# A change to a kernel

A Trainium2 kernel in raw Bass. Each change is traced through the code before it is run; then its result is given, and at the end why.

## The inputs

From the reference program:

~~~python
D_MODEL = 2048
BATCH = 1
SEQ = 256
DEPTH = 1
D_MIX = D_MODEL
D_SSM = D_MIX // 2
D_ATTN = D_MIX - D_SSM
HEAD_DIM = 64
N_HEADS = D_ATTN // HEAD_DIM
SSM_GROUP = 16
N_SSM_GROUPS = D_SSM // SSM_GROUP
SSM_STATE = 64
DILATIONS = ((128, 1), (512, 4), (2048, 16))
D_FF = ((8 * D_MODEL // 3 + 127) // 128) * 128
DT_MIN = 0.001
DT_MAX = 0.1
EPS = 1e-6
NEG_INF = -1e30
_first_inputs = first_inputs
_narrow_inputs = first_inputs
GRID_W = 64
CTX_LEN = 256
NH_A = 8
DK_A = 128
DV_A = 256
QK_A = NH_A * DK_A
V_A = NH_A * DV_A
CONV_W = 3
CHUNK = 64
M_INIT = -1e30
NH_B = 16
NKV_B = 4
HD_B = 128
Q_B = NH_B * HD_B
KV_B = NKV_B * HD_B
ROT_HALF = HD_B // 2
ROPE_THETA = 10000.0
Q_BLOCK = 128
ALPHA = (2 * DEPTH) ** 0.25
BETA = (8 * DEPTH) ** -0.25
KV_WIDTHS = (2 * QK_A, V_A, 4 * NH_A, KV_B, KV_B)
N_KV = 2 * QK_A + V_A + 4 * NH_A + 2 * KV_B
OUT_WIDTHS = (V_A, V_A, Q_B, Q_B, 2 * D_MODEL)
N_IN = N_KV + 2 * V_A + 2 * Q_B + 2 * D_MODEL
_drawn_inputs = setup_inputs
def setup_inputs(seed=0):
    out = dict(first_inputs(seed))
    for name, value in second_inputs(seed + 1).items():
        if name != "x":
            out[name + "_2"] = value
    return out
def setup_inputs(seed=0):
    import zlib
    import numpy as np
    out = dict(_drawn_inputs(seed))
    spreads = {}
    factors = {}
    for name, (base, spread) in spreads.items():
        noise = np.random.default_rng([zlib.crc32(name.encode()), seed]).standard_normal(out[name].shape)
        drawn = base * np.exp(spread * noise) if base else spread * noise
        out[name] = __import__('jax').numpy.asarray(drawn.astype(out[name].dtype))
    for name, factor in factors.items():
        out[name] = (out[name] * factor).astype(out[name].dtype)
    return out
~~~

## The kernel

This version passes the check below. Parts that the changes do not touch are left out, as marked.

~~~python
from contextlib import ExitStack
import numpy as np
import concourse.bass as bass
from concourse import mybir
F32 = mybir.dt.float32
F32R = mybir.dt.float32r
ALU = mybir.AluOpType
ACT = mybir.ActivationFunctionType
X_AXIS = mybir.AxisListType.X
P = 128
SEQ = 256
D = 2048
KT = D // P
D_FF = 5504
FT = D_FF // P
BLK = 512
HALF = D // 2
# ... lines 18 to 22 left out
EPS = 1e-6
SLOTS = 4
LEAD = 4
# ... lines 26 to 29 left out
NH_B, NKV_B, HD_B = 16, 4, 128
GRID_W = 64
ALPHA = 2.0 ** 0.25
GATE0 = 2 * NH_A * DK_A + NH_A * DV_A
KB0 = GATE0 + 4 * NH_A
JOBS = [("ffn1", None, None), ("w_u", 8, 2), ("w_qkv", 8, 6), ("glu", 4, 2), ("w_out", 8, 4), ("ffn2", None, None),
# ... lines 36 to 40 left out
def plan():
    chunk, pair, where = 0, 0, {}
    for name, nch, nb in JOBS:
# ... lines 44 to 48 left out
AT = plan()
TOTAL_CHUNKS = AT["end"][0]
class Steps:
    def __init__(self, eng, sem):
        self.eng, self.sem, self.n = eng, sem, 0
    def did(self, ins):
        self.n += 1
        ins.then_inc(self.sem, 1)
        return self.n
    def settle(self):
        self.eng.wait_ge(self.sem, self.n)
def build(nc, A, out):
    ctx = ExitStack()
    with ctx:
        def sem(name):
            return ctx.enter_context(nc.semaphore(name))
        top = [16512]
        def at(name, shape, dt=F32, offset=None):
            size = 4 * int(np.prod(shape[1:]))
            if offset is None:
                offset = top[0]
                top[0] += -(-size // 32) * 32
            assert offset + size <= 229344, (name, offset, size)
            return nc.alloc_sbuf_tensor_at(name, shape, dt, offset=offset)
# ... lines 73 to 79 left out
        resid = at("resid", [P, 2, D])
# ... lines 81 to 86 left out
        w_raw = at("w_raw", [P, SLOTS, 2 * BLK])
        w_hi = at("w_hi", [P, SLOTS, 2 * BLK], F32R)
        w_lo = at("w_lo", [P, SLOTS, 2 * BLK], F32R)
# ... lines 90 to 95 left out
        row_stats = at("row_stats", [P, 2, 4, 6])
        token_norm = at("token_norm", [P, 16])
        row_mv = token_norm[:, 0:4].rearrange("p (h v) -> p h v", h=2)
        norm_mean, norm_root, rstd, row_sq = (token_norm[:, 4 + 2 * n:6 + 2 * n] for n in range(4))
# ... lines 100 to 104 left out
        stage0 = top[0]
        r = Region(stage0)
# ... lines 107 to 110 left out
        ctx_nat = at("ctx_nat", [P, D], offset=r.o - 4 * 4 * BLK)
        ctx_tmp = at("ctx_tmp", [P, 4, P], offset=stage0_dscale)
        cx_stats = at("cx_stats", [P, 4, 6], offset=stage0_dscale)
        fin_row = at("fin_row", [P, D], offset=r.o - 4 * 4 * BLK)
        top_ffn = r.o
        acc = ctx.enter_context(nc.psum_tensor("acc", [P, 2, 2, BLK], F32))
        pst = ctx.enter_context(nc.psum_tensor("pst", [P, 4, BLK], F32))
        w_raw_ready = [sem(f"w_raw_ready{s}") for s in range(SLOTS)]
        w_hi_done, w_lo_done, w_used = sem("w_hi_done"), sem("w_lo_done"), sem("w_used")
        fetched = [sem("fetched_a"), sem("fetched_b")]
        consts_ready = sem("consts_ready")
        x_ready = [sem(f"x_ready{q}") for q in range(4)]
        tt_turned, tt_hi, tt_lo, pst_evac = sem("tt_turned"), sem("tt_hi"), sem("tt_lo"), sem("pst_evac")
        cn_mean, cn_root, cn_rstd = sem("cn_mean"), sem("cn_root"), sem("cn_rstd")
        dve_steps = sem("dve_steps")
        nt_square, nt_mean, nt_root, nt_diag = sem("nt_square"), sem("nt_mean"), sem("nt_root"), sem("nt_diag")
        nt_turned, nt_hi, nt_lo = sem("nt_turned"), sem("nt_hi"), sem("nt_lo")
        g_turned, g_hi_done, g_lo_done = sem("g_turned"), sem("g_hi_done"), sem("g_lo_done")
        c_loaded, c_silu = sem("c_loaded"), sem("c_silu")
        mod_ready = [sem("mod_ready0"), sem("mod_ready1")]
        mod_used, mod_copied, mod_picked, mod_added, mod_done = (
            sem("mod_" + n) for n in ("used", "copied", "picked", "added", "done"))
# ... lines 133 to 139 stand in the diff
            c = s if c is None else c
            if not isinstance(c, int) or c >= SLOTS:
# ... lines 142 to 161 stand in the diff
                c = None if i is None else i * k + s
                if eng is nc_act:
                    round_chunk(eng, s, c, None if i is None else i * (k // SLOTS) + s // SLOTS)
                else:
                    rest_chunk(eng, s, c)
        nc_act, nc_dve = nc.scalar, nc.vector
        def block_product(pe, s0, c0, hi, lo, par, nch, pair, between=None, turning=None, n=BLK, halves=False, first_k=0):
            pe.wait_ge(fetched[par], pair + 1)
            for j in range(nch):
                if turning is not None:
                    turning.before_chunk(j)
                pe.wait_ge(w_lo_done, c0 + j + 1)
                slot = (s0 + j) % SLOTS
                for kk in range(2):
                    k = 2 * j + kk
                    wh = w_hi[:, slot, kk * n:(kk + 1) * n]
                    wl = w_lo[:, slot, kk * n:(kk + 1) * n]
                    for h in range(2):
                        kx = (k + first_k) % (2 * nch)
                        xh, xl = hi[:, kx, h * P:(h + 1) * P], lo[:, kx, h * P:(h + 1) * P]
                        o = acc[:, par, h, 0:n]
                        pe.matmul(o, xh, wh, start=k == 0, stop=False)
                        pe.matmul(o, xh, wl, start=False, stop=False)
                        mm = pe.matmul(o, xl, wh, start=False, stop=k == 2 * nch - 1)
                    if halves and kk == 0:
                        between()
# ... lines 188 to 193 stand in the diff
        dscale_of["att"] = dscale_att
        def plan_turn(name, n, normed):
            turns[name] = (turn_count[0], turn_count[1], n, normed)
            turn_count[0] += n
            turn_count[1] += int(normed)
        for name, n, normed in (("att", 8, True), ("ssm", 8, True),
                                ("ha", 16, False), ("ob", 16, False), ("merge", 16, False)):
            plan_turn(name, n, normed)
        def norm_squares_act(act, src, junk):
            for h in range(2):
                act.activation(junk[:, h, :], src[:, h, :], ACT.Square,
                               accum_out=stat[:, h:h + 1]).then_inc(nt_square, 1)
        def norm_root_act(act, name):
            act.wait_ge(nt_mean, turns[name][1] + 1)
            act.activation(stat[:, 4:6], stat[:, 2:4], ACT.Sqrt).then_inc(nt_root, 1)
# ... lines 209 to 211 left out
        def norm_mean_dve(dve, name, width=D):
            dve.wait_ge(nt_square, 2 * (turns[name][1] + 1))
            dve.tensor_scalar(stat[:, 2:4], stat[:, 0:2], 1.0 / width, EPS, ALU.mult, ALU.add).then_inc(nt_mean, 1)
        def norm_diag_dve(dve, name):
            dve.wait_ge(nt_root, turns[name][1] + 1)
            steps.did(dve.reciprocal(stat[:, 6:8], stat[:, 4:6]))
# ... lines 218 to 221 left out
        def norm_dve(dve, name, width=D):
            norm_mean_dve(dve, name, width)
            norm_diag_dve(dve, name)
        def turn_act(act, name, gain=None, dst=0, bias=None, tiles=None):
            t0, _, n, _ = turns[name]
            for k in tiles or range(n):
                act.wait_ge(nt_turned, t0 + k + 1)
                o, i = operands(name)[0][:, dst + k, :], pst[:, (t0 + k) % 4, 0:SEQ]
                if bias is not None:
                    ins = act.activation(o, i, ACT.Identity, scale=gain[:, k:k + 1], bias=bias[:, k:k + 1])
                elif gain is not None:
                    ins = act.activation(o, i, ACT.Copy, scale=gain[:, k:k + 1])
                else:
                    ins = act.activation(o, i, ACT.Copy)
                ins.then_inc(nt_hi, 1)
        def turn_dve(dve, name, gain=None, dst=0, bias=None, tmp=None, tiles=None):
            t0, _, n, _ = turns[name]
            for k in tiles or range(n):
                dve.wait_ge(nt_hi, t0 + k + 1)
                o, i = operands(name)[1][:, dst + k, :], pst[:, (t0 + k) % 4, 0:SEQ]
                hi = operands(name)[0][:, dst + k, :].bitcast(F32)
# ... lines 243 to 354 left out
        def rows_mean_dve(dve, use):
# ... lines 356 to 361 left out
            dve.scalar_tensor_tensor(out=norm_mean, in0=row_mv[:, :, 1], scalar=EPS, in1=row_sq,
                                     op0=ALU.add, op1=ALU.add).then_inc(cn_mean, 1)
        def rows_root_act(act, use):
            act.wait_ge(cn_mean, use + 1)
            act.activation(norm_root, norm_mean, ACT.Sqrt).then_inc(cn_root, 1)
        def rows_rstd_dve(dve, use):
            dve.wait_ge(cn_root, use + 1)
            dve.reciprocal(rstd, norm_root).then_inc(cn_rstd, 1)
        class RowsFirst:
            def __init__(self, pe, use, loaded=None, ahead=0):
                self.pe, self.use, self.loaded, self.ahead = pe, use, loaded, ahead
            def before_chunk(self, j):
                for p in range(2 * j, 2 * j + 2) if j < 2 else (4, 5) if j == 2 else (6, 7) if j == 4 else ():
# ... lines 375 to 378 left out
                    if self.ahead and p % 2 == 0:
                        self.pe.wait_ge(fetched[1 - p // 2 % 2], AT["ffn2"][1] + 1)
# ... lines 381 to 384 left out
        class RowsAhead:
            def __init__(self, pe):
                self.pe, self.n = pe, 0
            def __call__(self):
                p = self.n - 26
                self.n += 1
                if 0 <= p < LEAD:
                    self.pe.wait_ge(fetched[1 - p // 2], AT["w_out"][1] + 2)
# ... lines 393 to 440 left out
        NB = 11
        LAST = D_FF - (NB - 1) * BLK
# ... lines 443 to 473 left out
        def mod_copy_act(act, blk):
            act.wait_ge(mod_used, blk * 8 + 8)
            act.activation(mod_nat[:], pst[:, 2, 0:SEQ], ACT.Copy).then_inc(mod_copied, 1)
# ... lines 477 to 500 left out
        def ffn_sp(sp, name, w_gate, w_up, w_down, between=None):
# ... lines 502 to 518 left out
        def hi_tiles(act, n_use, b):
            act.wait_ge(g_turned, b + (NB * n_use + 1))
            act.activation(g_hi[:, tiles_of(b), :], turned_tiles[:, 0:width(b) // P, :], ACT.Copy).then_inc(g_hi_done, 1)
        def lo_tiles(dve, n_use, b):
            dve.wait_ge(g_hi_done, b + (NB * n_use + 1))
            dve.tensor_tensor(g_lo[:, tiles_of(b), :], turned_tiles[:, 0:width(b) // P, :],
                              g_hi[:, tiles_of(b), :].bitcast(F32), ALU.subtract).then_inc(g_lo_done, 1)
        def turn_gated(pe, n_use, b, p):
            pe.wait_ge(fetched[1], p + 2)
# ... lines 528 to 533 left out
        def ffn_act(act, name, n_use):
            def it(b, s, c, p, i, blk):
# ... lines 536 to 543 left out
                act.wait_ge(w_used, c + 8)
                act.wait_ge(fetched[1], p + 1)
                for h in range(2):
                    ins = act.activation(silu_gate[:, h, 0:n], acc[:, 0, h, 0:n], ACT.Silu, scale=rstd[:, h:h + 1])
                ins.then_inc(fetched[0], 1)
# ... lines 549 to 560 left out
        def ffn_dve(dve, name, n_use, loaded=None):
            b0 = NB * n_use
            def it(b, s, c, p, i, blk):
# ... lines 564 to 572 left out
                dve.wait_ge(w_used, c + 16)
                dve.wait_ge(fetched[0], p + 2)
# ... lines 575 to 579 left out
                ins.then_inc(fetched[1], 1)
# ... lines 581 to 604 left out
        def down_evacuated(eng, q, p, n_use):
            if q % 2:
                eng.wait_ge(pst_evac, 2 * n_use + (q + 1) // 2)
            else:
                eng.wait_ge(fetched[q // 2], p + NB + 2)
# ... lines 610 to 613 left out
        def cx_turn_pe(pe, h, g, p0):
# ... lines 615 to 617 left out
            if n == 0:
                pe.wait_ge(fetched[0], p0 + NB + 2)
# ... lines 620 to 627 left out
        def cx_step_act(act, q, j):
            if (q, j) in CX_ROOT:
                act.wait_ge(cn_mean, CX_ROOT.index((q, j)) + 4)
                act.activation(norm_root[:, 0:1], norm_mean[:, 0:1], ACT.Sqrt).then_inc(cn_root, 1)
# ... lines 632 to 640 left out
        def cx_step_dve(dve, q, j):
            if q and j == LEAD + 1:
                dve.wait_ge(*((pst_evac, 2 + q // 2) if q % 2 == 0 else (fetched[q // 2], AT["ffn2"][1] + NB + 2)))
                rows_stats_dve(dve, q - 1)
            if (q, j) in CX_STATS:
# ... lines 646 to 651 left out
                dve.tensor_scalar(norm_mean[:, 0:1], row_mv[:, 0, 1:2], EPS, None, ALU.add).then_inc(cn_mean, 1)
            if (q, j) in CX_NORM:
                dve.wait_ge(cn_root, CX_NORM.index((q, j)) + 4)
                steps.did(dve.reciprocal(rstd[:, 0:1], norm_root[:, 0:1]))
                steps.settle()
                dve.tensor_scalar(ctx_nat[:], ctx_nat[:], row_mv[:, 0, 0:1], rstd[:, 0:1],
                                  ALU.subtract, ALU.mult).then_inc(cx_ready, 1)
            for h, g in cx_evacuations(q, j):
# ... lines 660 to 665 left out
                dve.tensor_tensor(act_lo[:, 4 * g:4 * g + 4, h * P:(h + 1) * P], ctx_tmp[:],
                                  act_hi[:, 4 * g:4 * g + 4, h * P:(h + 1) * P].bitcast(F32), ALU.subtract).then_inc(cx_lo, 1)
                dve.wait_ge(cx_lo, 4 * h + g + 1)
        def down_pe(pe, name, n_use, chained):
# ... lines 670 to 672 left out
            for q in range(4):
                if q % 2 == 0:
                    pe.wait_ge(fetched[q // 2], p0 + NB + 1)
                for j in range(DOWN_CHUNKS):
# ... lines 677 to 694 left out
                    pe.wait_ge(w_lo_done, s1 + DOWN_CHUNKS * q + j + 1)
                    slot = (s1 + DOWN_CHUNKS * q + j) % SLOTS
                    for k in range(2 * j, min(2 * j + 2, FT)):
                        wh = w_hi[:, slot, (k % 2) * BLK:(k % 2 + 1) * BLK]
                        wl = w_lo[:, slot, (k % 2) * BLK:(k % 2 + 1) * BLK]
# ... lines 700 to 705 left out
                    mm.then_inc(w_used, 1)
# ... lines 707 to 721 left out
        def down_dve(dve, name, n_use, chained):
            s0, p0 = AT[name]
            s1 = s0 + 16 * NB
            if chained:
                mod_scale_dve(dve)
                dve.wait_ge(sp_ready, 2)
                dve.reciprocal(pr(T1), pr(DEN)).then_inc(sp_recip, 1)
            for q in range(4):
                for j in range(LEAD, DOWN_CHUNKS + LEAD):
# ... lines 731 to 735 left out
                    elif q:
                        if j in (TURN_AT + LEAD, TURN_AT + LEAD + 1):
                            rows_lo_dve(dve, 1, 2 * q - 2 + j - TURN_AT - LEAD)
                        elif j == TURN_AT + LEAD + 2:
# ... lines 740 to 742 left out
                dve.wait_ge(w_used, s1 + DOWN_CHUNKS * (q + 1))
                o = resid[:, :, q * BLK:(q + 1) * BLK]
                ins = dve.scalar_tensor_tensor(out=o, in0=down_banks[q], scalar=0.5, in1=o,
                                               op0=ALU.mult, op1=ALU.add)
                ins.then_inc(pst_evac if q % 2 else fetched[q // 2], 1)
                if chained:
                    dve.wait_ge(*((pst_evac, (q + 1) // 2) if q % 2 else (fetched[q // 2], p0 + NB + 2)))
        def job(name):
            nch, nb = next((n, b) for j, n, b in JOBS if j == name)
            return AT[name] + (nch, nb)
        def pairs(eng, name, body, unrolled=False, peeled=0):
            s0, p0, nch, nb = job(name)
            if nb == 2 or unrolled or name == JOBS[-1][0]:
                for i in range(nb // 2):
                    s = s0 + 2 * nch * i
                    body(i, s, s, p0 + i)
            else:
                for i in range(peeled):
                    body(i, s0 + 2 * nch * i, s0 + 2 * nch * i, p0 + i)
                with eng.Fori(peeled, nb // 2) as i:
                    body(i, s0, i * (2 * nch) + s0, i + p0)
        def stream_sp(sp, name, w, col0, first_k=0):
            nch = job(name)[2]
            def body(i, s, c, p):
                for m in range(2):
                    for j in range(nch):
                        load_chunk(sp, s + nch * m + j, cols(w, (2 * j + first_k) % (2 * nch), (i * 2 + m) * BLK + col0),
                                   c + nch * m + j)
            pairs(sp, name, body, unrolled=bool(first_k))
        def stream_pe(pe, name, between=None, turning=None, halves=False, operand=None, flip=0, first_k=0):
            nch = job(name)[2]
# ... lines 774 to 779 stand in the diff
        def stream_split(eng, name, fetch=None, between=None, unrolled=False, after=None, late=None):
            nch = job(name)[2]
            waiting = []
            def fetch_waiting():
                for c, args in waiting:
                    eng.wait_ge(w_used, c)
                    fetch(*args)
                del waiting[:]
            def body(i, s, c, p):
                for m in range(2):
                    if late is not None:
                        for j in range(nch):
                            between()
                            if j == late:
                                fetch_waiting()
                            split_ahead(eng, s + nch * m, 2 * nch, None, nch, j + LEAD, j + LEAD + 1)
                        waiting.append((c + nch * (m + 1), (m, i * 2 + m, p)))
                        continue
                    if after is not None:
                        for j in range(nch):
                            split_ahead(eng, s + nch * m, 2 * nch, None, nch, j + LEAD, j + LEAD + 1)
                            after(eng, nch * m + j + LEAD)
                    elif between is None:
                        split_ahead(eng, s + nch * m, 2 * nch, None if isinstance(i, int) else i, nch)
                    else:
# ... lines 805 to 811 stand in the diff
            fetch_waiting()
        def spread(step, eng, steps, *names, skip=0, parts=1, early=None, tail=0):
            chunks = sum(job(name)[2] * job(name)[3] for name in names) * parts - skip - tail
            state = [-skip, 0]
            def between():
                if early is not None:
                    early(eng, state[0] + skip)
                state[0] += 1
                while state[1] < min(state[0] * steps // chunks, steps):
                    step(eng, state[1])
                    state[1] += 1
            return between
        r = Region(stage0)
        prj = r("prj", [P, 2, 3 * HALF])
        q_nat, k_nat, v_nat = (prj[:, :, n * HALF:(n + 1) * HALF] for n in range(3))
        att = q_nat
        turn_tmp = at("turn_tmp", [P, ST, FRAME // 2], offset=stage0 + 4 * 4 * HALF)
        u_t = r("u_t", [P, 8, SEQ])
        glu_in = at("glu_in", [P, 2, HALF], offset=r.o - 4 * 2 * HALF)
# ... lines 831 to 834 left out
        u_nat = at("u_nat", [P, 2, HALF], offset=r.o)
# ... lines 836 to 838 left out
        bs_re, bs_im = (at(n, [P, ST, 32], offset=stage0 + 4 * 2 * FT * SEQ + 4 * ST * 32 * k)
                        for k, n in enumerate(("bs_re", "bs_im")))
        cl_re0, cl_im0 = (at(n, [P, ST, 32], offset=16512 + 4 * 2 * D + 4 * KT * SEQ * k + 4 * 12 * SEQ)
                          for k, n in enumerate(("cl_re0", "cl_im0")))
        b_re0, b_im0 = (at(n, [P, 8, P], offset=16512 + 4 * 2 * D + 4 * KT * SEQ * k + 4 * 8 * SEQ)
                        for k, n in enumerate(("b_re0", "b_im0")))
# ... lines 845 to 848 left out
        mod_ring = [[at(f"mod_ring{u}{v}", [P, 2 * BLK], offset=o) for v, o in enumerate(offsets)]
                    for u, offsets in enumerate(((r.o, r.o + 4 * 2 * BLK), (top_ffn, mod_ring_top)))]
# ... lines 851 to 871 left out
        at_scores, at_max, at_probs, at_turned, at_copied, at_out, at_fetched = (
            sem("at_" + n) for n in ("scores", "max", "probs", "turned", "copied", "out", "fetched"))
# ... lines 874 to 878 left out
        def fetch_prj(act, dst):
            def fetch(m, blk, p):
# ... lines 881 to 883 left out
                ins.then_inc(fetched[m], 1)
# ... lines 885 to 887 left out
        def turn_qku_pe(pe, first, last, after):
            for m in range(2):
                pe.wait_ge(fetched[m], AT[after][1] + 1)
# ... lines 891 to 899 left out
        def turn_qku_fetch(eng, par, first, last, copy):
            for n, (dst, src, col, t) in enumerate(TQ):
                if n % 2 == par and first <= n < last:
# ... lines 903 to 907 left out
                    copy(o, i).then_inc(tq_fetched[par], 1)
# ... lines 909 to 913 left out
        def attention1_step_pe(pe, s):
            if s == 0:
                for par in range(2):
                    pe.wait_ge(y_stored[par], 2)
# ... lines 918 to 944 left out
        def attention1_step_act(act, s):
# ... lines 946 to 956 left out
            if 0 <= n < N_HEADS1:
# ... lines 958 to 960 left out
                act.activation(probs_t[:, n % 2, :], pst[:, 2 + n % 2, 0:3 * P], ACT.Copy).then_inc(at_copied, 1)
# ... lines 962 to 998 left out
        def ssm_params_pool(pool, steps):
            M, A_, S = ALU.mult, ALU.add, ALU.subtract
# ... lines 1001 to 1038 left out
            pool.tensor_tensor(pr(DEN), pr(DEN), pr(T1), A_).then_inc(sp_ready, 1)
# ... lines 1040 to 1113 left out
        def state_b_turn_pe(pe, part, p0):
            if part:
                pe.wait_ge(bs_stored, 2)
            else:
                pe.wait_ge(fetched[1], p0 + NB + 1)
# ... lines 1119 to 1122 left out
        def state_b_store_act(act, part):
            act.wait_ge(bs_turned, part + 1)
            for v in range(2):
                act.activation((bs_re, bs_im)[part][:, 16 * v:16 * v + 16, :],
                               acc[:, 1, v, :].rearrange("p (t o) -> p t o", t=16), ACT.Copy).then_inc(bs_stored, 1)
# ... lines 1128 to 1152 left out
        def lam_c_copy_act(act):
            act.wait_ge(lam_c, 1)
            act.wait_ge(w_used, AT["w_u"][0])
            act.activation(cl_re[:], cl_re0[:], ACT.Copy).then_inc(lam_c_done, 1)
            act.activation(cl_im[:], cl_im0[:], ACT.Copy).then_inc(lam_c_done, 1)
# ... lines 1158 to 1168 left out
        def lam_b_store_act(act, half):
            act.wait_ge(lam_b_turned, half + 1)
            for part, b in enumerate((lb_re, lb_im)):
                act.activation(b[:, 4 * half:4 * half + 4, :], pst[:, 2 + part, :].rearrange("p (c s) -> p c s", c=4),
                               ACT.Copy).then_inc(lam_b_stored, 1)
        def ssm_tables_pool(pool, steps):
            M, A_, S = ALU.mult, ALU.add, ALU.subtract
# ... lines 1176 to 1232 left out
        def ssm_half_pe(pe, n):
            i = n // 2
            if n == 0:
                for par in range(2):
                    pe.wait_ge(tq_fetched[par], 2)
# ... lines 1238 to 1267 left out
        def ssm_step_dve(dve, i):
            M, A_, S = ALU.mult, ALU.add, ALU.subtract
# ... lines 1270 to 1294 left out
        def ssm_steps_pool(pool, steps):
            M, A_, S = ALU.mult, ALU.add, ALU.subtract
# ... lines 1297 to 1312 left out
        def y_hi_act(act, n):
            act.activation(act_hi[:, 2 * n:2 * n + 2, :], u_t[:, 2 * n:2 * n + 2, :], ACT.Copy).then_inc(y_hi, 1)
        def y_lo_dve(dve, n):
            dve.wait_ge(y_hi, n + 1)
            dve.tensor_tensor(act_lo[:, 2 * n:2 * n + 2, :], u_t[:, 2 * n:2 * n + 2, :],
                              act_hi[:, 2 * n:2 * n + 2, :].bitcast(F32), ALU.subtract).then_inc(y_lo, 1)
        def y_turn_pe(pe):
            for par in range(2):
                pe.wait_ge(tq_fetched[par], 6)
# ... lines 1322 to 1327 left out
        def y_store(eng, par, copy):
            for h in range(2):
                eng.wait_ge(y_turned, 2 * par + h + 1)
                copy(ssm_y[:, h, par * BLK:(par + 1) * BLK], pst[:, 2 * par + h, :]).then_inc(y_stored[par], 1)
        def glu_pe(pe):
            s0, p0 = AT["glu"]
            for m in range(2):
                pe.wait_ge(fetched[m], p0 + 1)
            for m in range(2):
                if m:
                    pe.wait_ge(fetched[1], p0 + 2)
                for j in range(4):
                    if m == 0:
                        pe.wait_ge(y_lo, j + 1)
                    pe.wait_ge(w_lo_done, s0 + 4 * m + j + 1)
                    slot = (s0 + 4 * m + j) % SLOTS
                    for kk in range(2):
                        k = 2 * j + kk
                        wh, wl = w_hi[:, slot, kk * BLK:(kk + 1) * BLK], w_lo[:, slot, kk * BLK:(kk + 1) * BLK]
                        for h in range(2):
                            xh, xl = act_hi[:, k, h * P:(h + 1) * P], act_lo[:, k, h * P:(h + 1) * P]
# ... lines 1349 to 1352 left out
                    mm.then_inc(w_used, 1)
# ... lines 1354 to 1366 left out
        def glu_dve(dve):
            s0 = AT["glu"][0]
            for j in range(8):
                for s in range(ATT1_FIRST[j], ATT1_FIRST[j + 1]):
                    attention1_step_dve(dve, s)
                    if s == ATT1_FIRST[3]:
                        dve.wait_ge(w_used, s0 + 4)
# ... lines 1374 to 1381 left out
            dve.wait_ge(w_used, s0 + 8)
            glu_bias_dve(dve, 1)
        def glu_bias_dve(dve, m):
            dve.wait_ge(row_ready, 16)
            cs = slice(m * BLK, (m + 1) * BLK)
            dve.tensor_tensor(glu_in[:, :, cs], acc[:, 0, :, :],
                              row_bglu[:, cs].unsqueeze(1).broadcast_to([P, 2, BLK]), ALU.add).then_inc(fetched[1 - m], 1)
        def glu_sigmoid_act(act, m):
            act.wait_ge(fetched[1 - m], AT["w_out"][1] + 1)
            o = glu_in[:, :, m * BLK:(m + 1) * BLK]
            act.activation(o, o, ACT.Sigmoid).then_inc(glu_sig, 1)
        def glu_product_dve(dve, m):
            dve.wait_ge(glu_sig, m + 1)
            for par in range(2):
                dve.wait_ge(y_stored[par], 2)
# ... lines 1397 to 1404 left out
        def fetch_residual(dve):
            def fetch(m, blk, p):
# ... lines 1407 to 1410 left out
                dve.tensor_tensor(o, acc[:, 1 - m, :, :], o, ALU.add).then_inc(fetched[1 - m], 1)
# ... lines 1412 to 1435 left out
        area3 = r.o
        ha = r("ha", [P, 2, D])
# ... lines 1438 to 1441 left out
        ck_nat, ckb_nat, conv_acc_c = r("ck_nat", [P, 2, HALF]), r("ckb_nat", [P, 2, BLK]), r("conv_acc_c", [P, 4, SEQ])
        assert r.o <= area2
        cen, qk_nat = at("cen", [P, 2, D], offset=stage0), at("qk_nat", [P, 2, D], offset=area3)
        ux_t = at("ux_t", [P, KT, SEQ], offset=area3)
# ... lines 1446 to 1460 left out
        den = stat[:, 60:64].rearrange("p (a b) -> p a b", a=2)
        qb_nat, sg_a = at("qb_nat", [P, 2, D], offset=area1), at("sg_a", [P, 2, D], offset=area1)
        qb_t, sg_b = at("qb_t", [P, NH_B, SEQ], offset=area2), at("sg_b", [P, 2, D], offset=area2)
        ob = at("ob", [P, 2, D], offset=area4)
        r = Region(area5 + 4 * 2 * NKV_B * HD_B)
        rope_tmp = r("rope_tmp", [P, NH_B, 2, 32])
        hn = r("hn", [P, 3, 2 * NH_B])
        row2 = r("row2", [P, 3, 2 * NH_B])
        hn_keys = r("hn_keys", [P, 3, 2 * NKV_B])
        assert r.o <= top2
        probs2 = at("probs2", [P, 2, BLK], offset=area5)
# ... lines 1472 to 1477 stand in the diff
        gate_row, diag_g, ones_full = r("gate_row", [P, D]), r("diag_g", [P, 4, P]), r("ones_full", [P, P])
        assert r.o <= top2
        b2_consts, fin_loaded, mask_loaded, ln_loaded = (
            sem(n) for n in ("b2_consts", "fin_loaded", "mask_loaded", "ln_loaded"))
        ux_ready, ux_turned, ux_stored, ux_hi, ux_lo = (sem("ux_" + n) for n in ("ready", "turned", "stored", "hi", "lo"))
        gt_sel = sem("gt_sel")
        gt_prod, gt_pre, gt_ln, gt_rows, gt_exp_in, gt_exp, gt_w, gt_cols, gt_done = (
            sem("gt_" + n) for n in ("prod", "pre", "ln", "rows", "exp_in", "exp", "w", "cols", "done"))
        cv_turned, cv_acc, cv_silu = sem("cv_turned"), sem("cv_acc"), sem("cv_silu")
        ones_set = sem("ones_set")
        ks_turned, ks_scaled, ks_prod, ks_done = (sem("ks_" + n) for n in ("turned", "scaled", "prod", "done"))
# ... lines 1489 to 1495 left out
        a2_scores, a2_max, a2_probs, a2_turned, a2_out, a2_fetched = (
            sem("a2_" + n) for n in ("scores", "max", "probs", "turned", "out", "fetched"))
        a2_copied = sem("a2_copied")
        gr_diag, gr_row, gr_done = sem("gr_diag"), sem("gr_row"), sem("gr_done")
        end_done = sem("end_done")
        hr_sq, hr_ms, hr_root = (sem("hr_" + n) for n in ("sq", "ms", "root"))
        M_, A_, S_ = ALU.mult, ALU.add, ALU.subtract
        CK_STEPS = 8
        def ck_step_act(act, s):
            if s in (1, 5):
                act.wait_ge(cn_mean, 6 + s // 4)
                act.activation(norm_root, norm_mean, ACT.Sqrt).then_inc(cn_root, 1)
        def ck_step_dve(dve, s):
# ... lines 1509 to 1512 left out
            elif s == 2:
                dve.wait_ge(cn_root, 6)
                steps.did(dve.reciprocal(rstd, norm_root))
# ... lines 1516 to 1524 left out
            if s == 4:
# ... lines 1526 to 1529 left out
                dve.tensor_scalar(norm_mean, row_mv[:, :, 1], EPS, None, A_).then_inc(cn_mean, 1)
            elif s == 6:
                dve.wait_ge(cn_root, 7)
                steps.did(dve.reciprocal(rstd, norm_root))
                steps.settle()
            if s in (6, 7):
                h = s - 6
                dve.tensor_scalar(cen[:, h, :], resid[:, h, :], row_mv[:, h, 0:1], rstd[:, h:h + 1], S_, M_).then_inc(ux_ready, 1)
# ... lines 1538 to 1570 left out
        def ux_hi_act(act, p):
            if p < UX_PAIRS:
                act.activation(act_hi[:, 2 * p:2 * p + 2, :], ux_t[:, 2 * p:2 * p + 2, :], ACT.Copy).then_inc(ux_hi, 1)
        def ux_lo_dve(dve, p):
            if p < UX_PAIRS:
                dve.wait_ge(ux_hi, p + 1)
                dve.tensor_tensor(act_lo[:, 2 * p:2 * p + 2, :], ux_t[:, 2 * p:2 * p + 2, :],
                                  act_hi[:, 2 * p:2 * p + 2, :].bitcast(F32), S_).then_inc(ux_lo, 1)
# ... lines 1579 to 1628 left out
        def gates_dve_pre(dve, n_use):
            dve.wait_ge(gt_prod, 4 * (n_use + 1))
            dve.tensor_scalar(gate_pre[0:GP, :], pst[0:GP, 0, 0:SEQ], b_if_col[0:GP, :], None, A_).then_inc(gt_pre, 1)
# ... lines 1632 to 1680 left out
        CONVS = ((NH_A, conv_acc_c, 2), (0, conv_acc_x, 4))
# ... lines 1682 to 1691 left out
        def conv_step_dve(dve, use, g):
            w0, conv_acc, _ = CONVS[use]
# ... lines 1694 to 1788 left out
        def xv_step_pe(pe, s):
            if s == 0:
                pe.wait_ge(gt_pre, 2)
                for m in range(2):
                    pe.wait_ge(fetched[m], AT["x_v"][1] + 1)
# ... lines 1794 to 1917 left out
        def mlstm_step_dve(dve, half):
# ... lines 1919 to 1924 left out
            if s < NU:
# ... lines 1926 to 1928 left out
                dve.tensor_tensor(decay[:, s % 2, :, :], neg_mask[:, s % 2, :, :],
                                  m_bc[:, s % 2, 0:SEQ].unsqueeze(1).broadcast_to([P, 2, SEQ]), S_).then_inc(ml_mask, 1)
            if 1 <= s <= NU:
# ... lines 1932 to 1937 left out
                dve.scalar_tensor_tensor(out=o, in0=pst[:, 0, :].rearrange("p (a t) -> p a t", a=2),
                                         scalar=DK_A ** -0.5, in1=o, op0=M_, op1=M_).then_inc(ml_ws, 1)
        def head_norm_act(act):
            act.wait_ge(hr_ms, 1)
            act.activation(stat[:, 36:52], stat[:, 36:52], ACT.Sqrt).then_inc(hr_root, 1)
        def head_norm_dve(dve):
            dve.wait_ge(hr_sq, 2 * NH_A)
            dve.tensor_scalar(stat[:, 36:52], stat[:, 20:36], 1.0 / DV_A, EPS, M_, A_).then_inc(hr_ms, 1)
# ... lines 1946 to 1948 left out
        def gated_act(act, func, base):
            def fetch(m, blk, p):
                act.activation(acc[:, m, :, :], acc[:, m, :, :], func).then_inc(gate_ready, 1)
            return fetch
        def gated_dve(dve, dst, base, kind=None):
            def fetch(m, blk, p):
# ... lines 1955 to 1967 left out
                ins.then_inc(fetched[m], 1)
# ... lines 1969 to 1973 left out
        def qk_root_act(act, use, h):
            n, hs = qk_norm(use)[2], qk_norm(use)[4]
            act.wait_ge(hn_ms, 2 * use + h + 1)
            act.activation(hs[:, 1, h * n:(h + 1) * n], hs[:, 0, h * n:(h + 1) * n], ACT.Sqrt).then_inc(hn_root, 1)
# ... lines 1978 to 1980 left out
        def q_stored(eng, g):
            for m in range(2):
                eng.wait_ge(fetched[m], AT["x_q"][1] + 2 + g)
# ... lines 1984 to 1992 left out
        def q_root_act(act, g):
            act.wait_ge(hn_ms, 5 + g)
            act.activation(q_stat(1, g), q_stat(0, g), ACT.Sqrt).then_inc(hn_root, 1)
        def q_mean_dve(dve, g):
            dve.wait_ge(hn_sq, 2 * QH * (g + 1))
            dve.tensor_scalar(q_stat(0, g), q_stat(0, g), 1.0 / HD_B, EPS, M_, A_).then_inc(hn_ms, 1)
        def q_scale_dve(dve, g, h):
# ... lines 2000 to 2005 left out
            dve.tensor_tensor(x, x, q_stat(2, g)[:, h, :].unsqueeze(2).broadcast_to([P, QH, HD_B]), M_).then_inc(q_scaled, 1)
        def q_gain_pool(pool, g, h):
            pool.wait_ge(q_scaled, 2 * g + h + 1)
            x = qb_nat[:, h, D // 2 * g:D // 2 * (g + 1)].rearrange("p (n e) -> p n e", e=HD_B)
            pool.tensor_tensor(x, x, q_gain[:].unsqueeze(1).broadcast_to([P, QH, HD_B]), M_).then_inc(q_gained, 1)
# ... lines 2011 to 2027 left out
        def qk_part_dve(dve, use, h, part):
# ... lines 2029 to 2032 left out
            if part == 0:
                for m in range(2):
                    dve.wait_ge(fetched[m], AT[("x_qk", "x_o")[use]][1] + 1)
                steps.did(dve.tensor_tensor(y, src[:, h, :], src[:, h, :], M_))
                steps.settle()
            elif part == 1:
                steps.did(dve.tensor_reduce(sums, y.rearrange("p (n e) -> p n e", e=HD_B), X_AXIS, A_))
                steps.settle()
                dve.tensor_scalar(sums, sums, 1.0 / HD_B, EPS, M_, A_).then_inc(hn_ms, 1)
# ... lines 2042 to 2066 left out
        def qk_store_act(act, use, b):
# ... lines 2068 to 2071 left out
            act.activation(o, x, ACT.Copy).then_inc(hn_stored, 1)
# ... lines 2073 to 2139 left out
        def attention2_step_act(act, s):
# ... lines 2141 to 2148 left out
            if 0 <= u < NQ:
# ... lines 2150 to 2152 left out
                act.activation(probs2_t[:, u % 2, :], pst[:, 2, :], ACT.Copy).then_inc(a2_copied, 1)
        def attention2_step_dve(dve, s):
            u = s - 4
            if 0 <= u < NQ:
# ... lines 2157 to 2160 left out
                dve.tensor_scalar(ob[:, h, head * HD_B:(head + 1) * HD_B], pst[:, 3, 0:HD_B],
                                  row2[:, 2, u:u + 1], None, M_).then_inc(a2_fetched, 1)
            if s < NQ:
# ... lines 2164 to 2166 left out
                dve.tensor_scalar(row2[:, 0, s:s + 1], row2[:, 2, s:s + 1], -SCALE_B, None, M_).then_inc(a2_max, 1)
        def sg_fetch(act, sg):
            def fetch(m, blk, p):
                act.activation(sg[:, :, bass.ds(blk * BLK, BLK)], acc[:, m, :, :], ACT.Sigmoid).then_inc(fetched[m], 1)
            return fetch
        def ba_fetch(dve):
            def fetch(m, blk, p):
                o = sg_a[:, :, bass.ds(blk * BLK, BLK)]
                dve.tensor_tensor(o, o, acc[:, m, :, :], M_).then_inc(fetched[m], 1)
            return fetch
        bb_prod = sem("bb_prod")
        def bb_fetch(dve):
            def fetch(m, blk, p):
                o, g = (x[:, :, bass.ds(blk * BLK, BLK)] for x in (sg_a, sg_b))
                dve.tensor_tensor(g, g, acc[:, m, :, :], M_).then_inc(bb_prod, 1)
                dve.wait_ge(bb_prod, blk + 1)
                dve.tensor_tensor(o, o, g, A_).then_inc(fetched[m], 1)
            return fetch
        GR_STEPS = 5
        def gate_row_step_dve(dve, s):
# ... lines 2187 to 2190 left out
            else:
                dve.wait_ge(gr_row, s)
                dve.tensor_copy(gate_row[:, (s - 1) * BLK:s * BLK], pst[:, (s - 1) % 2, :]).then_inc(gr_done, 1)
            if s < 4:
                for t in range(4):
                    ins = dve.tensor_scalar(diag_g[:, t, :], ident[:], mod_col[:, 2 * KT + 4 * s + t, 0:1], None, M_)
# ... lines 2197 to 2203 left out
                    mm = pe.matmul(pst[:, s % 2, t * P:(t + 1) * P], ones_full[:], diag_g[:, t, :], start=True, stop=True)
                mm.then_inc(gr_row, 1)
        def wo_fetch(dve):
            def fetch(m, blk, p):
                t = sg_b[:, :, bass.ds(blk * BLK, BLK)]
                o = resid[:, :, bass.ds(blk * BLK, BLK)]
                g = gate_row[:, bass.ds(blk * BLK, BLK)].unsqueeze(1).broadcast_to([P, 2, BLK])
                dve.tensor_tensor(t, acc[:, m, :, :], g, M_).then_inc(bb_prod, 1)
                dve.wait_ge(bb_prod, blk + 5)
                dve.scalar_tensor_tensor(out=o, in0=o, scalar=ALPHA, in1=t, op0=M_, op1=A_).then_inc(fetched[m], 1)
                dve.wait_ge(fetched[m], p + 2)
# ... lines 2215 to 2240 stand in the diff
        B2_ROWS = ((q_gain[:], "q_norm_w_2"), (k_gain[:], "k_norm_w_2"))
        N_B2 = len(B2_LOADS) + len(B2_COLS) + len(B2_ROWS)
        block = ctx.enter_context(nc.Block())
        @block.sync
        def _(sp):
            sp.dma_start(ident[:], A["ident"]).then_inc(consts_ready, 16)
            sp.dma_start(gains[:].rearrange("p a k -> p (a k)"), A["gains"]).then_inc(consts_ready, 16)
            ffn_sp(sp, "ffn1", A["ffn1_w_gate"], A["ffn1_w_up"], A["ffn1_w_down"], load_rows)
            stream_sp(sp, "w_u", A["w_in"], 3 * HALF)
            stream_sp(sp, "w_qkv", A["w_in"], 0)
            stream_sp(sp, "glu", A["ssm_w_glu"], 0)
            stream_sp(sp, "w_out", A["w_out"], 0, first_k=8)
            ffn_sp(sp, "ffn2", A["ffn2_w_gate"], A["ffn2_w_up"], A["ffn2_w_down"])
            win2 = A["w_in_2"]
            for name, col in (("ctx_k", DK_A * NH_A), ("ctx_v", 2 * DK_A * NH_A), ("ctx_kv", KB0), ("x_qk", 0),
                              ("x_v", 2 * DK_A * NH_A), ("x_kv", KB0)) + tuple(
                    (n, KB0 + BLK * b) for n, b in (("x_o", 2), ("x_q", 10), ("x_z", 6), ("x_ga", 18), ("x_zb", 14), ("x_gb", 22))):
                stream_sp(sp, name, win2, col)
# ... lines 2259 to 2268 stand in the diff
            for j in range(LEAD):
                rows_hi_act(act, 0, j)
                round_chunk(act, j)
            ffn_act(act, "ffn1", 0)
            down_act(act, "ffn1", 0, True)
            stream_split(act, "w_u", fetch_prj(act, u_nat), after=mix_step_act)
            stream_split(act, "w_qkv", fetch_prj(act, prj),
                         spread(ssm_step_act, act, SSM_STEPS, "w_qkv", skip=SSM_SKIP, early=input_turns_act, tail=2))
            act.wait_ge(ssm_gelu, 8)
            act.wait_ge(w_used, AT["glu"][0])
            for n in range(4):
                y_hi_act(act, n)
            turn_qku_fetch(act, 0, 4, 12, lambda o, i: act.activation(o, i, ACT.Copy))
            y_store(act, 0, lambda o, i: act.activation(o, i, ACT.Copy))
# ... lines 2283 to 2290 left out
            act.wait_ge(w_used, AT["ffn2"][0])
            for p in range(LEAD):
# ... lines 2293 to 2296 left out
            def store(place):
                def fetch(m, blk, p):
                    act.activation(place(blk), acc[:, m, :, :], ACT.Copy).then_inc(fetched[m], 1)
                return fetch
            def store_values(dst):
                def fetch(m, blk, p):
                    act.activation(dst[:, :, bass.ds(blk * 2, 2), 0:DV_A],
                                   acc[:, m, :, :].rearrange("p h (n v) -> p h n v", v=DV_A), ACT.Copy).then_inc(fetched[m], 1)
                return fetch
# ... lines 2306 to 2338 left out
        def _(dve):
            nonlocal steps
            steps = Steps(dve, dve_steps)
            dve.sem_inc(fetched[0], 1)
            dve.sem_inc(fetched[1], 1)
# ... lines 2344 to 2375 left out
            dve.tensor_reduce(gate_sel[:], ident[:].rearrange("p (g c) -> p c g", c=4 * NH_A), X_AXIS, A_).then_inc(gt_sel, 1)
# ... lines 2377 to 2403 left out
        def _(pe):
# ... lines 2405 to 2443 left out
        def _(pool):
            steps = Steps(pool, pool_steps)
            pool.wait_ge(w_used, 8)
# ... lines 2447 to 2452 left out
            pool.wait_ge(w_used, AT["w_u"][0])
# ... lines 2454 to 2468 left out
            pool.wait_ge(w_used, AT["ffn2"][0])
# ... lines 2470 to 2485 left out
            pool.dma_start(ln_w_row[:], A["ln_w_2"].partition_broadcast(P)).then_inc(ln_loaded, 16)
            pool.dma_start(ln_b_row[:], A["ln_b_2"].partition_broadcast(P)).then_inc(ln_loaded, 16)
# ... lines 2488 to 2556 left out
~~~

## The check

Each version is built for the chip and then run in the instruction-level simulator with its race detector on. The run must end, and the outputs must be finite and agree with the reference within bounds. A version can fail by a data race, a semaphore race, a deadlock, NaN or inf, wrong values, a read of memory that it has not written, or a refusal by the build. The simulator fills memory that was never written with NaN and refuses most reads of bytes that still belong to an earlier tile.

## Change 1, to the kernel above

~~~diff
--- before.py
+++ after.py
@@ -133,7 +133,7 @@
         cx_loaded, cx_ready, cx_turned, cx_hi, cx_lo = (
             sem("cx_" + n) for n in ("loaded", "ready", "turned", "hi", "lo"))
         steps = None
-        out_done = sem("out_done")
+        out_done, half_done = sem("out_done"), sem("half_done")
         def cols(w, k0, col, n=BLK):
             return w.rearrange("(k p) n -> p k n", p=P)[:, k0:k0 + 2, bass.ds(col, n)]
         def load_chunk(sp, s, src, c=None):
@@ -142,20 +142,25 @@
                 sp.wait_ge(w_lo_done, c - SLOTS + 1)
             view = w_raw[:, s % SLOTS, 0:src.shape[1] * src.shape[2]].rearrange("p (k n) -> p k n", k=src.shape[1])
             sp.dma_start(view, src).then_inc(w_raw_ready[s % SLOTS], 16)
+        LAST_BLOCK = TOTAL_CHUNKS - 8
+        def weight_tiles(s):
+            if LAST_BLOCK <= s < LAST_BLOCK + LEAD:
+                return last_hi[:, s - LAST_BLOCK, :], last_lo[:, s - LAST_BLOCK, :]
+            return w_hi[:, s % SLOTS, :], w_lo[:, s % SLOTS, :]
         def round_chunk(act, s, c=None, q=None):
             if s >= TOTAL_CHUNKS:
                 return
             act.wait_ge(w_raw_ready[s % SLOTS], 16 * ((s // SLOTS if q is None else q) + 1))
             c = s if c is None else c
             if not isinstance(c, int) or c >= SLOTS:
-                act.wait_ge(w_used, c - SLOTS + 1)
-            act.activation(w_hi[:, s % SLOTS, :], w_raw[:, s % SLOTS, :], ACT.Copy).then_inc(w_hi_done, 1)
+                act.wait_ge(w_used, c - SLOTS + 1 if s < LAST_BLOCK + LEAD else s - 7)
+            act.activation(weight_tiles(s)[0], w_raw[:, s % SLOTS, :], ACT.Copy).then_inc(w_hi_done, 1)
         def rest_chunk(dve, s, c=None):
             if s >= TOTAL_CHUNKS:
                 return
             dve.wait_ge(w_hi_done, (s if c is None else c) + 1)
-            dve.tensor_tensor(w_lo[:, s % SLOTS, :], w_raw[:, s % SLOTS, :],
-                              w_hi[:, s % SLOTS, :].bitcast(F32), ALU.subtract).then_inc(w_lo_done, 1)
+            hi, lo = weight_tiles(s)
+            dve.tensor_tensor(lo, w_raw[:, s % SLOTS, :], hi.bitcast(F32), ALU.subtract).then_inc(w_lo_done, 1)
         def split_ahead(eng, s0, k, i, nch, first=LEAD, last=None):
             for j in range(first, nch + LEAD if last is None else last):
                 s = s0 + j
@@ -188,6 +193,23 @@
                 mm.then_inc(w_used, 1)
                 if between is not None:
                     between()
+        def last_product(pe, hi, lo, par, pair):
+            pe.wait_ge(fetched[par], pair + 1)
+            for h in range(2):
+                for j in range(8):
+                    pe.wait_ge(w_lo_done, LAST_BLOCK + j + 1)
+                    wh, wl = weight_tiles(LAST_BLOCK + j)
+                    for kk in range(2):
+                        k, cs = 2 * j + kk, slice(kk * BLK, (kk + 1) * BLK)
+                        xh, xl = hi[:, k, h * P:(h + 1) * P], lo[:, k, h * P:(h + 1) * P]
+                        o = acc[:, par, h, :]
+                        pe.matmul(o, xh, wh[:, cs], start=k == 0, stop=False)
+                        pe.matmul(o, xh, wl[:, cs], start=False, stop=False)
+                        mm = pe.matmul(o, xl, wh[:, cs], start=False, stop=k == 15)
+                    if h:
+                        mm.then_inc(w_used, 1)
+                if h == 0:
+                    mm.then_inc(half_done, 1)
         turns = {}
         turn_count = [0, 0, 0]
         dscale_of = {"ssm": dscale}
@@ -774,6 +796,9 @@
             x_hi, x_lo = (act_hi, act_lo) if operand is None else operands(operand)
             def body(i, s, c, p):
                 for m in range(2):
+                    if s + nch * m == LAST_BLOCK:
+                        last_product(pe, x_hi, x_lo, m, p)
+                        continue
                     block_product(pe, s + nch * m, c + nch * m, x_hi, x_lo, (m + flip) % 2, nch, p, between,
                                   turning if isinstance(i, int) and i == 0 and m == 0 else None, halves=halves, first_k=first_k)
             pairs(pe, name, body, between is not None, 0 if turning is None else 1)
@@ -805,7 +830,7 @@
                         for j in range(nch):
                             between()
                             split_ahead(eng, s + nch * m, 2 * nch, None, nch, j + LEAD, j + LEAD + 1)
-                    if fetch is not None:
+                    if fetch is not None and s + nch * m < LAST_BLOCK:
                         eng.wait_ge(w_used, c + nch * (m + 1))
                         fetch(m, i * 2 + m, p)
             pairs(eng, name, body, between is not None or unrolled)
@@ -1472,6 +1497,7 @@
         probs2_t = at("probs2_t", [P, 2, BLK], offset=area5 + 4 * 2 * NKV_B * HD_B)
         ob_hi = at("ob_hi", [P, KT, SEQ], F32R, offset=area3)
         ob_lo = at("ob_lo", [P, KT, SEQ], F32R, offset=stage0)
+        last_hi, last_lo = (at(n, [P, LEAD, 2 * BLK], F32R, offset=o) for n, o in (("last_hi", area3), ("last_lo", stage0)))
         r = Region(area4)
         ln_w_row, ln_b_row = r("ln_w_row", [P, D]), r("ln_b_row", [P, D])
         r = Region(area5)
@@ -2215,26 +2241,38 @@
                 rows_stats_dve(dve, blk)
             return fetch
         def end_act(act):
-            act.wait_ge(cn_mean, 8)
-            act.activation(norm_root, norm_mean, ACT.Sqrt).then_inc(cn_root, 1)
-        END_PARTS = tuple((h, slice(c * HALF, (c + 1) * HALF)) for h in range(2) for c in range(2))
+            for h in range(2):
+                act.wait_ge(cn_mean, 8 + h)
+                act.activation(norm_root[:, h:h + 1], norm_mean[:, h:h + 1], ACT.Sqrt).then_inc(cn_root, 1)
+        END_PARTS = ((0, 0, HALF), (0, HALF, D), (1, 0, HALF), (1, HALF, 3 * BLK), (1, 3 * BLK, D))
         def end_dve(dve):
-            steps.settle()
+            dve.wait_ge(ln_loaded, 32)
+            tail = slice(3 * BLK, D)
             for h in range(2):
+                if h:
+                    dve.wait_ge(w_used, TOTAL_CHUNKS)
+                else:
+                    dve.wait_ge(half_done, 1)
+                t, o = sg_b[:, h, tail], resid[:, h, tail]
+                steps.did(dve.tensor_tensor(t, acc[:, 1, h, :], gate_row[:, tail], M_))
+                steps.settle()
+                steps.did(dve.scalar_tensor_tensor(out=o, in0=o, scalar=ALPHA, in1=t, op0=M_, op1=A_))
+                steps.settle()
+                steps.did(dve.bn_stats(row_stats[:, h, 3, :], o))
+                steps.settle()
                 steps.did(dve.bn_aggr(row_mv[:, h, :], row_stats[:, h, :, :]))
-            steps.settle()
-            dve.tensor_scalar(norm_mean, row_mv[:, :, 1], EPS, None, A_).then_inc(cn_mean, 1)
-            dve.wait_ge(ln_loaded, 32)
-            for n, (h, cs) in enumerate(END_PARTS):
-                o = resid[:, h, cs]
-                steps.did(dve.scalar_tensor_tensor(out=o, in0=o, scalar=row_mv[:, h, 0:1], in1=ln_w_row[:, cs],
-                                                   op0=S_, op1=M_))
-                if n == 0:
-                    dve.wait_ge(cn_root, 8)
-                    steps.did(dve.reciprocal(rstd, norm_root))
-                steps.settle()
-                dve.scalar_tensor_tensor(out=o, in0=o, scalar=rstd[:, h:h + 1], in1=ln_b_row[:, cs],
-                                         op0=M_, op1=A_).then_inc(end_done, 1)
+                steps.settle()
+                dve.tensor_scalar(norm_mean[:, h:h + 1], row_mv[:, h, 1:2], EPS, None, A_).then_inc(cn_mean, 1)
+                for n, (_, a, b) in enumerate(part for part in END_PARTS if part[0] == h):
+                    o = resid[:, h, a:b]
+                    steps.did(dve.scalar_tensor_tensor(out=o, in0=o, scalar=row_mv[:, h, 0:1], in1=ln_w_row[:, a:b],
+                                                       op0=S_, op1=M_))
+                    if n == 0:
+                        dve.wait_ge(cn_root, 8 + h)
+                        steps.did(dve.reciprocal(rstd[:, h:h + 1], norm_root[:, h:h + 1]))
+                    steps.settle()
+                    dve.scalar_tensor_tensor(out=o, in0=o, scalar=rstd[:, h:h + 1], in1=ln_b_row[:, a:b],
+                                             op0=M_, op1=A_).then_inc(end_done, 1)
         B2_LOADS = ((gate_w[:], "gate_w"), (conv_w[:], "conv_w"),
                     (conv_b[:], "conv_b"), (mh_col[:], "mh_col"), (rope[:], "rope"))
         B2_COLS = ((b_if_col[0:4 * NH_A, :], "b_if_2"),)
@@ -2259,10 +2297,10 @@
             stream_sp(sp, "ba", A["w_branch_a_2"], 0)
             stream_sp(sp, "bb", A["w_branch_b_2"], 0)
             stream_sp(sp, "wo", A["w_out_2"], 0)
-            for n, (h, cs) in enumerate(END_PARTS):
+            for n, (h, a, b) in enumerate(END_PARTS):
                 sp.wait_ge(end_done, n + 1)
-                sp.dma_start(out.rearrange("(h p) d -> p h d", p=P)[:, h, cs], resid[:, h, cs]).then_inc(out_done, 16)
-            sp.wait_ge(out_done, 64)
+                sp.dma_start(out.rearrange("(h p) d -> p h d", p=P)[:, h, a:b], resid[:, h, a:b]).then_inc(out_done, 16)
+            sp.wait_ge(out_done, 16 * len(END_PARTS))
         @block.scalar
         def _(act):
             act.wait_ge(consts_ready, 32)
~~~

### Trace

1. The hunks in order.
 - `half_done` is a new semaphore.
 - `weight_tiles` sends chunks LB..LB+3 (LB = `LAST_BLOCK` = `TOTAL_CHUNKS - 8`) to `last_hi`/`last_lo`; `round_chunk` and `rest_chunk` use it, and the `w_used` wait becomes `s - 7` from LB+4 on.
 - `last_product` runs the last block h-outer, into `acc[:, 1, h, :]`.
 - `stream_pe` calls it when `s + nch * m == LAST_BLOCK`.
 - `stream_split` drops the last wait and fetch.
 - `last_hi` is placed at `area3`, `last_lo` at `stage0`.
 - `end_act`/`end_dve` work per half, with `cn_mean` and `cn_root` reaching 8 and 9.
 - The output goes out as five DMAs, `out_done` 80.

2. Which trips meet LB? `pairs` unrolls `JOBS[-1]`, and `stream_sp(sp, "wo", ...)` is the last stream printed. With D=2048, "wo" has nch 8 and four blocks, so LB is its chunk 24: i=1, m=1. In `Fori` jobs s is the static first-iteration number, well below LB, so neither `weight_tiles` nor the comparisons misfire there. `last_hi` is bound before the block functions run, and is only looked up for chunks in range.

3. Splitting by hand. At block LB-8 the split-ahead covers j=4..11, chunks LB-4..LB+3. LB-4..LB-1 go to the usual slots. LB..LB+3 go to `last_*` after `w_used >= s-3`, that is LB-3..LB. At block LB it covers LB+4..LB+11; the last four return at `s >= TOTAL_CHUNKS`.

4. Is a slot overwritten early by LB+4? Its slot equals that of LB and LB-4, but LB lives in `last_hi`, so the former tenant is LB-4. Its wait is s-7 = LB-3, which says chunks through LB-4 are used. For LB+7 the wait is LB, covering LB-1. The four counts are exact. `rest_chunk` follows through `w_hi_done`, so `w_lo` inherits the order. `w_raw` still recycles on `w_lo_done`, which comes after both reads of the slot.

5. Deadlock? The h=0 pass needs all eight chunks while issuing no `w_used` increment. The largest value ScalarE needs is LB, reached by block LB-8. SP needs only `w_lo_done`. VectorE waits for `w_used >= LB` at the LB-8 fetch before splitting LB+4, and PE can reach that value with chunks already split. No cycle appears. After h=0, `half_done` rises once; h=1 adds eight to `w_used`, ending at `TOTAL_CHUNKS`, which `end_dve` waits for.

6. Do `last_hi` and `last_lo` hit live data? Each is 4*1024*4 = 16384 bytes, exactly the size of `ob_hi` and `ob_lo` (16*256*4) at the same offsets. Writing starts after `w_used >= LB-3`, with 20 or more "wo" chunks finished, so the "bb" product that would read `ob_*` is over. `sg_a`, `sg_b`, `ln_w_row` and `gate_row` sit at `area1`, `area2`, `area4` and `area5`. `sg_a` and `sg_b` are modified by `bb_fetch` while the `ob` operand is being multiplied, so they are apart from these bytes.

7. Which operand does "wo" read? The body of `operands` and the PE call are left out. `stream_pe` defaults to `act_hi, act_lo`. If "merge" pointed at `ob_*`, the new tiles would overwrite it; no printed line shows that. This remains the open point.

8. Parity and `between`: `last_product` uses par m=1, and `wo_fetch` reads `acc[:, m]`, so flip is 0 there. It omits `between()`; whether "wo" passes one on PE is not shown. The fetch's `bb_prod` increment and the last `fetched[1]` increment go away together with their own waits inside `wo_fetch`.

9. PSUM. `acc` is [P,2,2,512] fp32, so each (par, h) is one 2 KiB bank. VectorE reads (1,0) after `half_done` while PE writes (1,1). The Trainium skill's PSUM page makes collisions a matter of the same bank and quadrant, so two banks are safe. That increment is on the matmul itself, which that page accepts as completion, and matmuls finish in program order. Each bank gets its own `start=k == 0`, so clearing one group leaves the other. Entry is guarded by `fetched[1] >= p+1`, met by the previous pair's m=1 fetch.

10. `end_dve`, h=0. The product reads one PSUM tensor and `gate_row` and writes `sg_b[:, 0, 1536:2048]`; `settle`; the residual update; `settle`; `bn_stats` over 512 into block 3; `settle`; `bn_aggr`; `settle`. The dropped leading `settle` might expose blocks 0 to 2 of `row_stats`. `settle` waits for the whole count `self.n`, so any earlier counted `bn_stats` is covered; the body of `rows_stats_dve` is left out. `gate_row`'s tail was read at the same place by the old block-3 fetch, after the same LB-8 fetch and its wait, so nothing before it moved.

11. Small columns. `norm_mean[:, 0:1]` increments `cn_mean` to 8; ScalarE writes `norm_root[:, 0:1]`, `cn_root` 8; `reciprocal` waits for 8, then `settle` precedes the use of `rstd[:, 0:1]`. For h=1 the columns are disjoint and the values are 9. The previous use, `cn_root` 7 in `ck_step_dve`, was waited for and settled, which leaves 8 as the next value. `end_act` comes after ScalarE's splits, none of which depend on `end_dve`.

12. Normalisation parts: h=0 covers 0:1024 and 1024:2048; h=1 covers 0:1024, 1024:1536 and 1536:2048. Every column is written once. Each subtraction is settled before the in-place scale. `row_mv[:, h]` stays fixed for its half. The moved `ln_loaded` wait needs Pool's two DMAs; their gating is left out, but an event generated only inside the end section would be needed to block it, and none is printed.

13. Output. `end_done` rises 2 then 3 in `END_PARTS` order, so SP's n+1 waits match. While one part leaves, VectorE writes other columns or the other half. Five DMAs give 80, equal to `16 * len(END_PARTS)`.

14. Operands are legal: the products take one PSUM input each, `last_*` are F32R written by ScalarE and VectorE like `w_hi`/`w_lo`, and addresses stay within existing buffers. One more semaphore counts against the 256 on the core, of which some are reserved; the total cannot be formed.

15. No fault follows from the printed lines. The riskiest new access is the write of `last_hi`/`last_lo` over `ob_*` during "wo"; `act.wait_ge(w_used, c - SLOTS + 1 ...)` orders it after "bb". The residual doubt is the unseen "merge" operand and any PE `between`. The forecast is a pass.

Verdict before the run: it passes the check (chance of passing: 86 in 100).

### Result

The version passed the check. It also gave the right result on a Trainium2 chip.

## Why change 1 passed

A near version failed with a data race:

~~~text
RaceCondition: Single-core race (core 0)
WRITE(w_hi_57) without proper synchronization with prior op READ(w_hi_57) which is PE instruction #7621, but this WRITE is only synchronized with PE instructions through #7615.
Prior Instruction I-15961 :  PE Matmult out=[dt.float32@acc_set+512:[[2048, 128], [1, 384]]] in=[dt.float32r@w_hi_57_set:[[4096, 128], [1, 384]], dt.float32r@act_lo_51_set+128:[[4096, 128], [1, 128]]] start_tensor_calc=False stop_tensor_calc=False tile_size=(128, 128) tile_position=(0, 0) 
[cut]
~~~

From that version to this one:

~~~diff
--- before.py
+++ after.py
@@ -143,8 +143,8 @@
             view = w_raw[:, s % SLOTS, 0:src.shape[1] * src.shape[2]].rearrange("p (k n) -> p k n", k=src.shape[1])
             sp.dma_start(view, src).then_inc(w_raw_ready[s % SLOTS], 16)
-        LAST = TOTAL_CHUNKS - 8
+        LAST_BLOCK = TOTAL_CHUNKS - 8
         def weight_tiles(s):
-            if LAST <= s < LAST + LEAD:
-                return last_hi[:, s - LAST, :], last_lo[:, s - LAST, :]
+            if LAST_BLOCK <= s < LAST_BLOCK + LEAD:
+                return last_hi[:, s - LAST_BLOCK, :], last_lo[:, s - LAST_BLOCK, :]
             return w_hi[:, s % SLOTS, :], w_lo[:, s % SLOTS, :]
         def round_chunk(act, s, c=None, q=None):
@@ -154,5 +154,5 @@
             c = s if c is None else c
             if not isinstance(c, int) or c >= SLOTS:
-                act.wait_ge(w_used, c - SLOTS + 1 if s < LAST + LEAD else s - 7)
+                act.wait_ge(w_used, c - SLOTS + 1 if s < LAST_BLOCK + LEAD else s - 7)
             act.activation(weight_tiles(s)[0], w_raw[:, s % SLOTS, :], ACT.Copy).then_inc(w_hi_done, 1)
         def rest_chunk(dve, s, c=None):
@@ -198,6 +198,6 @@
             for h in range(2):
                 for j in range(8):
-                    pe.wait_ge(w_lo_done, LAST + j + 1)
-                    wh, wl = weight_tiles(LAST + j)
+                    pe.wait_ge(w_lo_done, LAST_BLOCK + j + 1)
+                    wh, wl = weight_tiles(LAST_BLOCK + j)
                     for kk in range(2):
                         k, cs = 2 * j + kk, slice(kk * BLK, (kk + 1) * BLK)
@@ -797,5 +797,5 @@
             def body(i, s, c, p):
                 for m in range(2):
-                    if s + nch * m == LAST:
+                    if s + nch * m == LAST_BLOCK:
                         last_product(pe, x_hi, x_lo, m, p)
                         continue
@@ -831,5 +831,5 @@
                             between()
                             split_ahead(eng, s + nch * m, 2 * nch, None, nch, j + LEAD, j + LEAD + 1)
-                    if fetch is not None and s + nch * m < LAST:
+                    if fetch is not None and s + nch * m < LAST_BLOCK:
                         eng.wait_ge(w_used, c + nch * (m + 1))
                         fetch(m, i * 2 + m, p)
~~~

It holds because the special final block is selected by a name that no other printed line binds. All these helpers are closures inside `build`, which later executes `LAST = D_FF - (NB - 1) * BLK` = 5504 - 10*512 = 384. The near version also named its chunk bound `LAST`. A closure reads the binding current when it runs, so its helpers saw 384 in place of `TOTAL_CHUNKS - 8`.

There, `s < LAST + LEAD` meant s < 388, so every chunk whose static number `s` was 388 or more took `s - 7` instead of `c - SLOTS + 1`. With four slots, chunk s reuses the slot of s - 4, and that tenant is finished only at `w_used` = s - 3. The wait was four chunks too weak. The message fits: a write of `w_hi_57` against a matmul still reading it, ordered only through PE #7615 when #7621 was needed. That matmul is 384 columns wide, which is likely ffn2's narrow last block. The exact chunk is not printed.

`LAST_BLOCK = TOTAL_CHUNKS - 8` keeps the relaxed wait to the last four chunks, LB+4 to LB+7, whose slots' previous tenants are LB-4 to LB-1. The rule comes from the code's scoping and slot arithmetic; the message shows the race.

The trace in hindsight. The forecast was right. Step 4 decided it: s-7 suffices only because LB to LB+3 live in `last_hi`. But the trace took LB as `TOTAL_CHUNKS - 8` throughout and never checked whether a name in `build` is rebound later, so it passed over the trap that broke the near version. Its step 2 reasoning about `s` needs that binding.

Steps 7, 8, 10 and 12 rested on left-out lines: the "merge" operand, a PE `between`, `rows_stats_dve` and Pool's gating. Step 6 inferred that the buffers are apart from their use rather than from printed offsets. The pass settles that none of these broke the simulated run, and the reported chip run gave the right result.

To carry over. When a change adds a constant that closures in a long builder function read, search the whole function for a later binding of that name. Then check that any relaxed slot wait applies only to chunks whose earlier tenants really moved elsewhere.
